# A change to a kernel

A Trainium2 kernel in Tile. Each change is traced through the code before it is run; then its result is given, and at the end why.

## The inputs

From the reference program:

~~~python
D_MODEL = 1024
BATCH = 1
SEQ = 512
DEPTH = 1
GRID_W = 64
CTX_LEN = 256
CTX_CHUNK = 64
N_MOD = 6
EPS = 1e-6
HG_HEADS = 8
HG_HEAD_K = 128
HG_HEAD_V = D_MODEL // HG_HEADS
HG_KEY = HG_HEADS * HG_HEAD_K
HG_VAL = HG_HEADS * HG_HEAD_V
GLA_HEADS = 4
GLA_KEY = D_MODEL // 2
GLA_VAL = D_MODEL
GLA_HEAD_K = GLA_KEY // GLA_HEADS
GLA_HEAD_V = GLA_VAL // GLA_HEADS
GLA_GATE_RANK = 16
GLA_GATE_NORMALIZER = 16.0
IN_SIZES = (HG_KEY, HG_KEY, HG_KEY, HG_VAL, HG_VAL,
            GLA_KEY, GLA_KEY, GLA_VAL, GLA_VAL, GLA_GATE_RANK, GLA_GATE_RANK,
            D_MODEL, D_MODEL)
D_IN = 3 * HG_KEY + 2 * HG_VAL + 2 * GLA_KEY + 2 * GLA_VAL + 2 * GLA_GATE_RANK + 2 * D_MODEL
PEER_HEADS = 8
PEER_N_KEYS = 128
PEER_EXPERTS = PEER_N_KEYS * PEER_N_KEYS
PEER_QUERY_DIM = 256
PEER_SUB_DIM = PEER_QUERY_DIM // 2
PEER_TOPK = 16
PEER_BLOCK = 128
DEPTH_2 = 2
HA = 4
DA = 64
HB = 8
NOPE_B = 64
ROPE_B = 32
V_B = 64
Q_RANK = 256
KV_RANK = 128
HC = 8
KVC = 2
G_C = HC // KVC
def setup_inputs(seed=0):
    out = dict(first_inputs(seed))
    for name, value in second_inputs(seed + 1).items():
        if name != "x":
            out[name + "_2"] = value
    return out
def setup_inputs(seed=0):
    import zlib
    import numpy as np
    out = dict(_drawn_inputs(seed))
    spreads = {}
    factors = {'ctx': 3.703,
     'c_ctx': 5.358,
     'ada_b': 3.591,
     'hgrn_norm_g': 4.377,
     'gla_gk_w': 3.103,
     'gla_gk_b': 8.0,
     'gla_norm_g': 5.253,
     'norm_ffn_g': 8.0,
     'peer_wq': 3.518,
     'peer_k1': 3.608,
     'peer_k2': 3.591,
     'peer_u': 3.932,
     'peer_v': 3.519,
     'g_norm1_2': 8.0,
     'g_diff_2': 8.0,
     'g_cq_2': 8.0,
     'g_ckv_2': 8.0,
     'sink_2': 8.0,
     'b_gate_2': 8.0,
     'g_norm2_2': 6.61,
     'conv_b_2': 7.085,
     'g_final_2': 2.835}
    for name, (base, spread) in spreads.items():
        noise = np.random.default_rng([zlib.crc32(name.encode()), seed]).standard_normal(out[name].shape)
        drawn = base * np.exp(spread * noise) if base else spread * noise
        out[name] = jnp.asarray(drawn.astype(out[name].dtype))
    for name, factor in factors.items():
        out[name] = (out[name] * factor).astype(out[name].dtype)
    return out
~~~

## The kernel

This version passes the check below. Parts that the changes do not touch are left out, as marked.

~~~python
import math
from contextlib import ExitStack
import numpy as np
import concourse.bass as bass
import concourse.tile as tile
from concourse import mybir
from concourse.bass import IndirectOffsetOnAxis
F32 = mybir.dt.float32
F16 = mybir.dt.float16
F32R = mybir.dt.float32r
I32 = mybir.dt.int32
U32 = mybir.dt.uint32
AF = mybir.ActivationFunctionType
OP = mybir.AluOpType
# ... lines 15 to 17 left out
P = 128
D = 1024
T = 512
C = 256
# ... lines 22 to 26 left out
NCH = 8
# ... lines 28 to 35 left out
NSL = 64
# ... lines 37 to 47 left out
    at = 0
# ... lines 49 to 63 left out
def body(tc, I, O, dbg=None):
    nc = tc.nc
    V, S, TE, G, SP = nc.vector, nc.scalar, nc.tensor, nc.gpsimd, nc.sync
    es = ExitStack()
    def pool(name, bufs=1, space=None, side=None, ctx=es):
# ... lines 69 to 78 left out
    wts = pool("wts")
    sm = pool("sm")
# ... lines 81 to 87 left out
        at = VEC[name][0] + i
# ... lines 89 to 102 left out
        raw = wts.tile([P, 1024], F32, tag="wr", name="wr", bufs=NWR)
# ... lines 104 to 121 left out
        V.tensor_tensor(t, y, y, op=OP.mult)
        V.scalar_tensor_tensor(t, t, -0.5, v, op0=OP.mult, op1=OP.mult)
        V.scalar_tensor_tensor(y, t, 1.5, y, op0=OP.add, op1=OP.mult)
    def rsqrt(dst, v, n):
        t = sm.tile([P, 24], F32, tag="rs_t", name="rs_t", bufs=2)[:, :n]
        V.tensor_scalar(t.bitcast(I32), v.bitcast(I32), 1, None, op0=OP.logical_shift_right)
        V.tensor_scalar(dst.bitcast(I32), t.bitcast(I32), -1.0, float(0x5F3759DF), op0=OP.mult, op1=OP.add)
# ... lines 129 to 131 left out
        return sm.tile([P, 16], F32, tag=tag, name=tag, bufs=4)[:, :n]
    def tables():
        return tc.keep_in_program_order(S.preload_act_table_set(LN_EXP)).ins
# ... lines 135 to 142 left out
    class Stat:
        def __init__(self, np_, tag, n):
            self.np, self.tag, self.n, self.acc = np_, tag, n, None
        def add(self, x, scale=1.0, pin=False):
            keep = tc.keep_in_program_order if pin else (lambda i: i)
# ... lines 148 to 153 left out
        def tile(self):
            return self.np.tile([P, self.n], F32, tag=self.tag + "q", name="rR", bufs=1)
# ... lines 156 to 162 left out
    def norm_r(src, n_tok, mm, wk, tag="mm"):
# ... lines 164 to 176 left out
        V.tensor_scalar(t, x, ZMIN, None, op0=OP.max)
# ... lines 178 to 196 left out
    def ada_step(wk, rows, n=1):
        for _ in range(min(n, len(ada_todo))):
            src, bias, dst, i, i0, which = ada_todo.pop()
            raw = wts.tile([P, 1024], F32, tag="wr", name="wa", bufs=NWR)
            SP.dma_start(raw, src[i])
            j, k = (i + i0) // 8, (i + i0) % 8
            for w in which:
                if k == 0:
                    ada_cols[w] = sm.tile([P, 8], F32, tag=f"ac{w}", name="ac", bufs=2)
                junk = wk.tile([P, 1024], mybir.dt.bfloat16, tag="aj", name="aj", bufs=1)
                V.scalar_tensor_tensor(junk, raw, 1.0, rows[w], op0=OP.mult, op1=OP.mult,
                                       accum_out=ada_cols[w][:, k:k + 1])
# ... lines 209 to 214 left out
        V.tensor_scalar(e, t, ZMIN, None, op0=OP.max)
# ... lines 216 to 218 left out
        V.tensor_tensor(t, t, e, op=OP.mult)
# ... lines 220 to 233 left out
    with ExitStack() as e1:
# ... lines 235 to 245 left out
        with ExitStack() as e2:
# ... lines 247 to 270 left out
            def ada_dve(raw, j, k, w):
                junk = wa0.tile([P, 1024], mybir.dt.bfloat16, tag="aj", name="aj", bufs=1)
                col = acol[w][:, j, k:k + 1]
                V.scalar_tensor_tensor(junk, raw, 1.0, rows1[w], op0=OP.mult, op1=OP.mult, accum_out=col)
# ... lines 275 to 338 left out
        wk = pool("wk1", ctx=er)
# ... lines 340 to 436 left out
        def gla_dir(d, lg, sc, kf, q, v, vc, v0, dv, o, first, last):
# ... lines 438 to 495 left out
            for i0 in range(0, NCH, 2):
                j = i0 // 2 % per
                if j == 0:
                    U = [gps.tile([P, 512], F32, tag="g", name="U") for _ in range(2)]
                us = [(i, order[i], U[i % 2][:, j * dv:(j + 1) * dv]) for i in (i0, i0 + 1) if i < NCH - 1]
                for i, c, u in us:
                    TE.matmul(u, kr[c % 2][:, c // 2], v[:, c // 2, v0:v0 + dv], start=True, stop=True)
                for i, c, u in us:
# ... lines 504 to 508 left out
        def head_out(o, gate, gcol, yh):
# ... lines 510 to 512 left out
            for m in range(4):
                junk = wk.tile([P, 256], mybir.dt.bfloat16, tag="hj", name="hj", bufs=1)[:, :dv]
                S.activation(junk, o[m // per][:, m % per * dv:(m % per + 1) * dv], AF.Square, accum_out=ss[:, m:m + 1])
# ... lines 516 to 558 left out
        wk = pool("wk1g", ctx=er)
# ... lines 560 to 566 left out
        for hh, at, n in ((H, 0, T), (HC, T, C)):
# ... lines 568 to 605 left out
        wk = pool("wk1b", ctx=ey)
# ... lines 607 to 659 left out
    sidx = spp.tile([P, NSL], I32, name="sidx")
    sgate = spp.tile([P, NSL], F32, name="sgate")
    sdot = spp.tile([P, NSL], F32, name="sdot")
# ... lines 663 to 665 left out
    def fetch(wk, table, n, bufs):
        t = wk.tile([P, 1024], F32, tag="ut", name="ut", bufs=bufs)
        G.indirect_dma_start(t, None, table, IndirectOffsetOnAxis(ap=sidx[:, n:n + 1], axis=0))
        return t
    NUT = 4
    with ExitStack() as e1:
        mm = pool("mm2", 5, PSUM, ctx=e1)
        gps = pool("g2", 3, PSUM, ctx=e1)
        wk = wk2 = pool("wk2", ctx=e1)
# ... lines 675 to 681 left out
        wk = wk2
# ... lines 683 to 689 left out
        hb = wk.tile([P, 4, T], F16, name="hb")
        iob = wk.tile([P, P, 4], F16, name="iob")
        hrow = rp.tile([P, 1024], F32, name="hrow")
        V.tensor_copy(iob, iota[:, :, None].to_broadcast([P, P, 4]))
        rows = {}
        for (i, j) in RANKS:
            rows[i] = rows.get(i, 0) + 1
        def top16(v_, i_, src, n):
            s2 = wk.tile([P, P], F32, tag="s2", name="s2", bufs=2)[:, :n]
            V.max(v_[:, 0:8], src)
            V.max_index(i_[:, 0:8], v_[:, 0:8], src)
            V.match_replace(s2, v_[:, 0:8], src, -3.0e38)
            V.max(v_[:, 8:16], s2)
            V.max_index(i_[:, 8:16], v_[:, 8:16], s2)
        def router():
            for h in range(8):
                vs, xs = [], []
                for half in range(2):
                    wh, wl = getw(I["wq"][h * 2 + half], P)
                    ps = mm.tile([P, 512], F32, tag="mm", name="pq")
                    for k in range(KT):
                        mm3(ps, wh[:, k], wl[:, k], H[:, 0, k], H[:, 1, k], k == 0, k == KT - 1)
                    q = wk.tile([P, T], F32, tag="q", name="q", bufs=2)
                    S.copy(q, ps)
                    yield 1.2
                    ps = gps.tile([P, 512], F32, tag="g", name="ps")
                    for m in range(4):
                        TE.matmul(ps[:, m * P:(m + 1) * P], q[:, m * P:(m + 1) * P], kk[:, half], start=True, stop=True)
                    s_ = wk.tile([P, 4, P], F32, tag="s", name="s", bufs=2)
                    S.copy(s_.rearrange("p a b -> p (a b)"), ps)
                    v_ = wk.tile([P, 4, 16], F32, tag="v", name="v", bufs=4)
                    i_ = wk.tile([P, 4, 16], U32, tag="i", name="i", bufs=4)
                    for m in range(4):
                        top16(v_[:, m], i_[:, m], s_[:, m], P)
                        if m == 1:
                            yield 3.3
                    x_ = wk.tile([P, 4, 16], F32, tag="x", name="x", bufs=4)
                    if half == 0:
                        V.tensor_scalar(x_, i_, 128.0, None, op0=OP.mult)
                    else:
                        V.tensor_copy(x_, i_)
                    vs.append(v_)
                    xs.append(x_)
                    yield 3.5
                cand = wk.tile([P, 2, 4, NCAND], F32, tag="cand", name="cand", bufs=1)
                for w, src in enumerate((vs, xs)):
                    at = 0
                    for i in range(8):
                        n = rows[i]
                        V.tensor_tensor(cand[:, w, :, at:at + n], src[0][:, :, i:i + 1].to_broadcast([P, 4, n]),
                                        src[1][:, :, 0:n], op=OP.add)
                        at += n
                    V.tensor_tensor(cand[:, w, :, at:at + 8], src[0][:, :, 8:16],
                                    src[1][:, :, 0:1].to_broadcast([P, 4, 8]), op=OP.add)
                    yield 1.6
                tv = wk.tile([P, 4, 16], F32, tag="tv", name="tv", bufs=2)
                ti = wk.tile([P, 4, 16], U32, tag="ti", name="ti", bufs=2)
                for m in range(4):
                    top16(tv[:, m], ti[:, m], cand[:, 0, m], NCAND)
                    if m == 1:
                        yield 2.4
                V.tensor_tensor(gall[:, :, h], tv, tv[:, :, 0:1].to_broadcast([P, 4, 16]), op=OP.subtract)
                tf = wk.tile([P, 4, 16], F32, tag="tf", name="tf", bufs=2)
                V.tensor_copy(tf, ti)
                yield 2.8
                for hf in range(4):
                    eq = wk.tile([P, 16, NCAND], F32, tag="eq", name="eq", bufs=1)
                    V.tensor_tensor(eq, iota[:, None, :NCAND].to_broadcast([P, 16, NCAND]),
                                    tf[:, hf, :, None].to_broadcast([P, 16, NCAND]), op=OP.is_equal)
                    V.tensor_tensor(eq, eq, cand[:, 1, hf, None, :].to_broadcast([P, 16, NCAND]), op=OP.mult)
                    V.tensor_reduce(eall[:, hf, h * 16:(h + 1) * 16], eq, axis=AX.X, op=OP.add)
                    yield 3.0
                own(sidx[:, h * 8:h * 8 + 8], eall[:, 3, h * 16:h * 16 + 16].rearrange("p (s i) -> p s i", s=2))
                ready[0] += 8
            S.activation(gall, gall, AF.Exp)
            gs = wk.tile([P, 4, 8], F32, name="gs")
            V.tensor_reduce(gs, gall, axis=AX.X, op=OP.add)
            V.reciprocal(gs, gs)
            for m in range(4):
                V.tensor_tensor(gall[:, m], gall[:, m], gs[:, m, :, None].to_broadcast([P, 8, 16]), op=OP.mult)
# ... lines 770 to 779 stand in the diff
                tp = gps.tile([P, 512], F32, tag="g", name="tpg")
                for m in range(4):
                    TE.transpose(tp[:, m * P:(m + 1) * P], src[:, m], ident)
                S.activation(abg, tp, AF.Copy, scale=2.0 ** 15) if w == 2 else S.copy(hb[:, w], tp)
            S.copy(hb[:, 2], abg)
            V.tensor_tensor(hb[:, 3], abg, hb[:, 2], op=OP.subtract)
            yield 0.7
            for tb in range(DT // TB):
                stg = wk.tile([P, P, TB], F32, tag="stg", name="stg", bufs=2)
                for t4 in range(TB // 4):
                    t = tb * TB + t4 * 4
                    oh = wk.tile([P, 4, P, 4], F16, tag="oh", name="oh", bufs=2)
                    for i in (0, 2):
                        V.tensor_tensor(oh[:, i:i + 2], (oh[:, 0] if i else iob)[:, None].to_broadcast([P, 2, P, 4]),
                                        hb[:, i:i + 2, None, t:t + 4].to_broadcast([P, 2, P, 4]),
                                        op=OP.mult if i else OP.is_equal)
                    ps = gps.tile([P, 512], F32, tag="g", name="pg").rearrange("p (t a) -> p t a", t=4)
                    for j in range(4):
                        for i in range(2):
                            TE.matmul(ps[:, j], oh[:, 1, :, j], oh[:, 2 + i, :, j], start=i == 0, stop=i == 1)
                    S.activation(stg[:, :, t4 * 4:t4 * 4 + 4], ps.rearrange("p t a -> p a t"), AF.Copy, scale=2.0 ** -15)
                    yield 1.4
                SP.dma_start(Gd[tb], stg.rearrange("p a t -> p (a t)"))
        def own_dots():
            hf = wk.tile([P, KT, 2, NS], F32, tag="oh", name="hf", bufs=2)
            V.tensor_tensor(hf, r32(H[:, 0, :, None, DT:]).to_broadcast([P, KT, 2, NS]),
                            r32(H[:, 1, :, None, DT:]).to_broadcast([P, KT, 2, NS]), op=OP.add)
            for i in range(2):
                ps = gps.tile([P, 512], F32, tag="g", name="tph2")
                for k in range(4):
                    TE.transpose(ps[:, k * P:(k + 1) * P], hf[:, 4 * i + k].rearrange("p s t -> p (s t)"), ident)
                S.copy(hrow[:, i * 512:i * 512 + 512], ps)
            yield 1.2
            us, LAG = [], 3
            for n in range(NSL + LAG):
                if n < NSL:
# ... lines 816 to 823 stand in the diff
        lane, mine = router(), own_dots()
        WORK = 8 * 36.2 + 4.7 + 1.4 * DT / 4 + 1.3 * NSL
        spent = n_own = 0.0
        Hd = H[:, :, :, :DT]
        first = [(mm.tile([P, 512], F32, tag="mm", name="pu")[:, :DT], *w) for w in preu]
        mm_tiles(first, Hd)
        for a in range(P):
            if first:
                ps = first.pop(0)[0]
            else:
                wh, wl = getw(I["peer_u"][a], P)
                ps = mm.tile([P, 512], F32, tag="mm", name="pu")[:, :DT]
                mm_tiles([(ps, wh, wl)], Hd)
            t = gl.tile([P, DT], F32, tag="gel", name="gel", bufs=4)
            S.activation(t, ps, AF.Gelu)
            SP.dma_start(geld[a // GA, :, a % GA], t)
            if a % 8 in (1, 4, 6):
                ada_step(wk, rows2)
            while spent < WORK * min(1.0, (a + 1) / 122.0):
                c = next(lane, None)
                m = None
                if n_own == 0 or (n_own <= ready[0] and n_own < (NSL + 1) * (spent - 60.0) / (WORK - 90.0)):
                    m = next(mine, None)
                    n_own += 1
                if c is None and m is None:
                    m = next(mine, None)
                    n_own += 1
                    if m is None:
                        break
                spent += (c or 0.0) + (m or 0.0)
        for _ in lane:
            pass
        for _ in mine:
            pass
        S.activation(sdot, sdot, AF.Gelu)
        V.tensor_tensor(sgate, sgate, sdot, op=OP.mult)
    hd = pool("hd", 1, DRAM).tile([KT, P, T], F32, name="hd")
    hcd = pool("hcd", 1, DRAM).tile([KT, P, C], F32, name="hcd")
    gd2 = pool("gd2", 1, DRAM).tile([24, P, N2], F32, name="gd2")
    ehc = ExitStack()
    HC = pool("hcp", side="right", ctx=ehc).tile([P, KT, C], F32, name="HC")
    SP.dma_start(HC, I["ctx2T"])
    en = ExitStack()
    nv = pool("nv2", side="right", ctx=en)
    nps = pool("nps2", 2, PSUM, ctx=en)
    cs2 = pool("cs2")
    cb = cs2.tile([P, 4, T], F32, name="cb")
    SP.dma_start(cb, I["cb"])
    maskr = cs2.tile([P, 3, P], F32R, name="maskr")
    S.copy(maskr[:, 0], ident)
    S.copy(maskr[:, 1], ca[:, CA["wprev"]:CA["wprev"] + 128])
    S.copy(maskr[:, 2], ca[:, CA["wnext"]:CA["wnext"] + 128])
    def mod_ctx(l, HC, RC, wk):
        eu = ExitStack()
        UC = pool(f"uc{l}", ctx=eu).tile([P, 2, KT, C], F32R, name=f"UC{l}")
        def fill():
            A = modA(None, "g_norm1", l * 8, mod2[l], 1, 1, f"An{l}1")
            norm_apply(HC, RC(), A, mod2[l][:, 0, :, 1], UC, wk)
        return eu, UC, fill
    eu, UC, fill = mod_ctx(0, HC, lambda: stc.rms(nps, "n"), nv)
    with ExitStack() as e1:
        mm = pool("mm2b", 6, PSUM, ctx=e1)
        wk = pool("wk3", ctx=e1)
        stc, st1, st2 = Stat(nv, "c", C), Stat(nv, "x", T), Stat(nv, "y", T)
        ys = wk.tile([P, 1024], F32, name="ys")
        LAG = 3
        vs, n_own = [], 0
        for g in range(NG):
            W = []
            GL = 4
            for a0 in range(0, GA, GL):
                gt = wk.tile([P, DT // TB, GL, TB], F32, tag="gt", name="gt", bufs=2)
                at = (g * GA + a0) * TB
                G.dma_start(gt.rearrange("p t a x -> p t (a x)"),
                             Gd[:, :, at:at + GL * TB].rearrange("t b x -> b t x"))
                ge = wk.tile([P, GL, DT], F32, tag="ge", name="ge", bufs=3)
                G.dma_start(ge, geld[g, :, a0:a0 + GL])
                for a in range(GL):
                    t3 = ge[:, a].rearrange("p (t x) -> p t x", x=TB)
                    V.tensor_tensor(t3, t3, gt[:, :, a], op=OP.mult)
                    w_ = wk.tile([P, 2, DT], F32R, tag="W", name="W", bufs=NW)
                    split(w_[:, 0], w_[:, 1], ge[:, a])
                    W.append(w_)
            for j in range(KT):
                wh, wl = getw(I["peer_v"][g * KT + j], P)
                ps = mm.tile([P, 512], F32, tag="mm", name="pvv")[:, :DT]
                for a in range(GA):
                    mm3(ps, wh[:, a], wl[:, a], W[a][:, 0], W[a][:, 1], a == 0, a == GA - 1)
                V.scalar_tensor_tensor(X[:, j, :DT], ps, mod1[:, 5, j, 0:1], X[:, j, :DT], op0=OP.mult, op1=OP.add)
                while n_own < NSL + LAG and n_own < (NSL + LAG) * (g * KT + j + 1) / ((NG - 2) * KT):
                    if n_own < NSL:
                        vs.append(fetch(wk, I["peer_vr"], n_own, LAG))
# ... lines 916 to 924 stand in the diff
                        yps = mm.tile([P, 512], F32, tag="mm", name="yps")
                        for k in range(4):
                            TE.transpose(yps[:, k * P:(k + 1) * P], ys[:, (j + k) * P:(j + k + 1) * P], ident)
                    for i in range(2):
                        at = j % 4 * P + i * NS
                        V.scalar_tensor_tensor(X[:, j, DT:], yps[:, at:at + NS], mod1[:, 5, j, 0:1], X[:, j, DT:],
                                               op0=OP.mult, op1=OP.add)
                if g == NG - 2:
                    stc.add(HC[:, j], pin=True)
                if g == NG - 1 and j == 2:
                    fill()
                if g == NG - 1:
                    st1.add(X[:, j])
                    st2.add(X[:, j], cv("final_g", j))
    assert len(ada_todo) == 48
    dump("x2", X)
    if dbg and dbg.get("stop") == 2:
        ehx.close()
        es.close()
        return
    pre2 = []
    def mod_lat(l, eu, HX, RX, GX, wk):
        pre2.extend(getw(I[f"w2_{l}"][i], P) for i in range(3))
        U = pool(f"u{l}", ctx=eu).tile([P, 2, KT, T], F32R, name=f"U{l}")
        A = modA(None, "g_norm1", l * 8, mod2[l], 1, 0, f"An{l}0")
        if GX is not None:
            V.tensor_tensor(A, A, GX, op=OP.mult)
        norm_apply(HX, RX(), A, mod2[l][:, 0, :, 0], U, wk)
        return U
    sums = []
    def r_first():
        sums.extend(st.sums(nps, "n") for st in (st1, st2))
        R = st2.tile()
        t = tables()
        V.tensor_scalar(R, sums[0], EPS / D, EPS * EPS, op0=OP.mult, op1=OP.add)
        V.scalar_tensor_tensor(R, sums[1], 1.0 / D, R, op0=OP.mult, op1=OP.add)
        power(R, R, after=t)
        return R
    U = mod_lat(0, eu, X, r_first, cv("final_g", 0, 8), nv)
    R = st1.tile()
    power(R, sums[0], 1.0 / D, eps)
    for k in range(KT):
        V.scalar_tensor_tensor(X[:, k], X[:, k], cv("final_g", k), R, op0=OP.mult, op1=OP.mult)
        SP.dma_start(hd[k], X[:, k])
        SP.dma_start(hcd[k], HC[:, k])
    dump("x3", X)
    en.close()
    HX = X
    for l in range(2):
        ctxq = l == 0
        NQ = N2 if ctxq else T
        QO = C if ctxq else 0
        wn = [0]
        w2 = I[f"w2_{l}"]
        def next2():
            wn[0] += 1
            return pre2.pop(0) if pre2 else w2[wn[0] - 1]
        M2 = mod2[l]
        ehc.close()
        ehx.close()
        yd = pool(f"yd{l}", 1, DRAM).tile([3, 4, P, NQ], F32, name=f"yd{l}")
        ea = ExitStack()
        tps = pool(f"tp5{l}", 1, PSUM, ctx=ea)
        ops_ = pool(f"op{l}", 1, PSUM, ctx=ea)
        mm = pool(f"mm5{l}", 2, PSUM, ctx=ea)
        sps = pool(f"sp{l}", 2, PSUM, ctx=ea)
        wk = pool(f"wk6{l}", side="right", ctx=ea)
        NP, NV = (9, 6) if ctxq else (11, 7)
        qnd = pool(f"qnd{l}", 1, DRAM, ctx=ea).tile([4, P, 2, NQ], F32R, name=f"qnd{l}")
        qrd = pool(f"qrd{l}", 1, DRAM, ctx=ea).tile([2, P, 2, NQ], F32R, name=f"qrd{l}")
        knd = pool(f"knd{l}", 1, DRAM, ctx=ea).tile([4, P, 2, N2], F32R, name=f"knd{l}")
        krd = pool(f"krd{l}", 1, DRAM, ctx=ea).tile([32, 2, N2], F32R, name=f"krd{l}")
        vbd = pool(f"vbd{l}", 1, DRAM, ctx=ea).tile([6, P, 512], F32, name=f"vbd{l}")
        kcd = pool(f"kcd{l}", 1, DRAM, ctx=ea).tile([P, 2, N2], F32R, name=f"kcd{l}")
        qcd = pool(f"qcd{l}", 1, DRAM, ctx=ea).tile([4, 2, P, NQ], F32R, name=f"qcd{l}")
        vcd = pool(f"vcd{l}", 1, DRAM, ctx=ea).tile([P, 6, P], F32, name=f"vcd{l}")
        def projT(src, lat=True, ctx=True, M=P, F=1024):
            wh, wl = src if isinstance(src, tuple) else getw(src, M, F)
            out = []
            for on, uu, n in ((lat, U, T), (ctx, UC, C)):
# ... lines 1005 to 1045 left out
        def softmax(sp, nk, sink=None):
# ... lines 1047 to 1052 left out
            S.activation(pt[:, :nk], sp[:, :nk], AF.Exp, scale=-1.0, bias=mn, accum_out=z)
# ... lines 1054 to 1309 left out
        for bi, (q0, m) in enumerate(blocks):
# ... lines 1311 to 1314 left out
            for g in range(2):
                ws = []
                for r in range(4):
# ... lines 1318 to 1332 left out
                    i_ = g * 4 + r
                    p_, rz = softmax(sp, nk, (cv("sink", l * 8 + i_), nsink[:, i_:i_ + 1]))
# ... lines 1335 to 1349 left out
        if dbg and f"ya{l}" in dbg and f"yw{l}" in dbg:
            for i_, nm_ in enumerate(("ya", "yb", "yw")):
                for k in range(4):
                    SP.dma_start(dbg[f"{nm_}{l}"][:, k], yd[i_, k, :, QO:])
# ... lines 1354 to 1399 left out
        us = {}
        if ctxq:
            us[1] = pool(f"fc{l}", side="right", ctx=ef).tile([P, 2, KT, C], F32R, name=f"U2{l}1")
        def ffn_in(w):
            A = modA(None, "g_norm2", l * 8, M2, 4, w, f"Af{l}{w}")
            norm_apply(HC if w else HX, sts[w].rms(nps, "n"), A, M2[:, 3, :, w], us[w], nv)
# ... lines 1406 to 1419 left out
        with ExitStack() as e2:
            pref = [getw(I[f"up_{l}"][i], P) for i in range(NPF[l])]
            us[0] = pool(f"f{l}", ctx=e2).tile([P, 2, KT, T], F32R, name=f"U2{l}0")
# ... lines 1423 to 1431 left out
            for i, t_ in enumerate(toks):
                mm_tiles([(pp[i], *w) for pp, w in zip(first, pref)], us[t_[3]])
            def up_pair(f):
                ab = []
# ... lines 1436 to 1438 left out
                for half in range(2):
# ... lines 1440 to 1444 left out
                    for t_, ps in zip(toks, pps[half]):
                        mm_tiles([(ps, *w_)], us[t_[3]])
                for half in range(2):
# ... lines 1448 to 1456 left out
                    ab.append(t)
                S.activation(ab[0], ab[0], AF.Silu)
                V.tensor_tensor(ab[0], ab[0], ab[1], op=OP.mult)
                hd_ = wk.tile([P, 2, NQ], F32R, tag="hid", name="hid", bufs=GRP[0] + LEAD)
                split(hd_[:, 0], hd_[:, 1], ab[0])
# ... lines 1462 to 1483 left out
        if ctxq:
# ... lines 1485 to 1487 left out
            U = mod_lat(1, eu, HX, lambda: sts[0].rms(nps, "n"), None, nv)
# ... lines 1489 to 1521 left out
        at, n = VEC[name]
# ... lines 1523 to 1604 left out
        at = np.cumsum([0, 512, 512, 512, 256, 128, 32, 512, 128, 128])
# ... lines 1606 to 1665 left out
~~~

## The check

Each version is built for the chip and then run in the instruction-level simulator with its race detector on. The run must end, and the outputs must be finite and agree with the reference within bounds. A version can fail by a data race, a semaphore race, a deadlock, NaN or inf, wrong values, a read of memory that it has not written, or a refusal by the build. The simulator fills memory that was never written with NaN and refuses most reads of bytes that still belong to an earlier tile. Tile gives a tile its slot at its first write; tiles of one tag take their slots in the order in which the code first writes them, while other ready work may be reordered; a deadlock over slots is found when the kernel is built. The race detector takes semaphore waits and drains, with what follows from them, as order. Queue order serves between TensorE's matmuls and transposes, except in the row-tile case below; on another engine it does not order a compute instruction's write after an earlier compute instruction's read, whatever the distance. It also counts as data races, when nothing orders them, two engines on one PSUM bank and 32-partition quadrant, reads included; two matmuls from different row tiles of one tiling mode into one bank and quadrant; and two Pool instructions in which different Q7 cores both read or both write the same 16 partitions, the cores being counted from each operand's start partition. A wait on an engine's compute instruction covers its earlier compute instructions. Most reads of SBUF or PSUM bytes last written under another tensor's name are refused, padding included.

## Change 1, to the kernel above

~~~diff
--- before.py
+++ after.py
@@ -770,10 +770,10 @@
             own(sgate.rearrange("p (h i) -> p h i", i=8), gall[:, 3].rearrange("p h (s i) -> p s h i", s=2))
             ei = wk.tile([P, 4, P], F32, tag="s", name="ei", bufs=2).bitcast(I32)
             V.tensor_copy(ei, eall)
-            ab = wk.tile([P, 2, 4, P], I32, tag="ut", name="ab", bufs=NUT)
+            ab = wk.tile([P, 2, 4, P], I32, tag="oh", name="ab", bufs=2)
             V.tensor_scalar(ab[:, 0], ei, 7, None, op0=OP.logical_shift_right)
             V.tensor_scalar(ab[:, 1], ei, 127, None, op0=OP.bitwise_and)
-            abf = wk.tile([P, 2, 4, P], F32, tag="ut", name="abf", bufs=NUT)
+            abf = wk.tile([P, 2, 4, P], F32, tag="oh", name="abf", bufs=2)
             V.tensor_copy(abf, ab)
             yield 4.0
             for w, src in enumerate((abf[:, 0], abf[:, 1], gall.rearrange("p m h i -> p m (h i)"))):
@@ -816,8 +816,8 @@
                     us.append(fetch(wk, I["peer_ur"], n, NUT))
                 if n >= LAG:
                     junk = wk.tile([P, 1024], mybir.dt.bfloat16, tag="aj", name="aj", bufs=1)
-                    V.scalar_tensor_tensor(junk, us[n - LAG], 1.0, hrow, op0=OP.mult, op1=OP.mult,
-                                           accum_out=sdot[:, n - LAG:n - LAG + 1])
+                    tc.keep_in_program_order(V.scalar_tensor_tensor(
+                        junk, us[n - LAG], 1.0, hrow, op0=OP.mult, op1=OP.mult, accum_out=sdot[:, n - LAG:n - LAG + 1]))
                 yield 1.3 if n >= LAG else 0.0
         NG, GA = 16, 8
         ready = [0]
@@ -916,9 +916,10 @@
                     if n_own >= LAG:
                         n = n_own - LAG
                         if n == 0:
-                            V.tensor_scalar(ys, vs[n], sgate[:, n:n + 1], None, op0=OP.mult)
+                            i_ = V.tensor_scalar(ys, vs[n], sgate[:, n:n + 1], None, op0=OP.mult)
                         else:
-                            V.scalar_tensor_tensor(ys, vs[n], sgate[:, n:n + 1], ys, op0=OP.mult, op1=OP.add)
+                            i_ = V.scalar_tensor_tensor(ys, vs[n], sgate[:, n:n + 1], ys, op0=OP.mult, op1=OP.add)
+                        tc.keep_in_program_order(i_)
                     n_own += 1
                 if g == NG - 2:
                     if j % 4 == 0:
~~~

### Trace

1. The diff, hunk by hunk.
 - Hunk 1 (`router`): `ab` and `abf`, both `[P, 2, 4, P]` of 4 bytes, leave tag `ut` (NUT = 4 slots) for tag `oh` (2 slots) of `wk2`.
 - Hunk 2 (`own_dots`): the dot of `us[n - LAG]` with `hrow` into `junk` and a column of `sdot` is wrapped in `tc.keep_in_program_order`. Operands are the same.
 - Hunk 3 (expert loop of `wk3`): the two forms of the `ys` update are kept in `i_`, which is passed to `tc.keep_in_program_order`. Tag `ut` there has `LAG` = 3 slots.

2. Sizes in tag `oh`. `oh` is 4·128·4 fp16 = 4096 bytes per partition. `hf` is `[P, KT, 2, NS]` fp32; with KT = 8 and two halves of NS = 64 tokens (DT = 384, 128 own tokens) it is 8·2·64·4 = 4096. `ab` and `abf` are 2·4·128·4 = 4096. All four users ask for `bufs=2`, so the tag does not grow. `ut` keeps 4 slots of 4096 for `fetch`. No space grows.

3. Does the order of first writes in `oh` close a cycle over two slots? At a = 0 the loop calls `next(lane)`, then `n_own == 0` lets `next(mine)` run, which writes `hf` before its first yield. That is slot 0. `hf` is read by eight `TE.transpose` calls, all emitted before `yield 1.2`.
 - `ab` comes after all eight heads and takes slot 1, never used before.
 - `abf` takes slot 0, after the `hf` transposes, which stand far earlier in the code.
 - The first `oh` tile takes slot 1. The last reader of `ab` is `V.tensor_copy(abf, ab)`, earlier.
 - The second `oh` takes slot 0 after the transposes of `abf[:, 0]` and `abf[:, 1]`, which are emitted before the `for tb` loop.
 - Later `oh` tiles alternate behind the matmuls of two steps before, as they did.
 Every release depends only on instructions that come earlier in the code, so the rotation closes even in strict program order.

4. Are bytes read under a stale name? `ab[:, 0]` and `ab[:, 1]` together write all 4096 bytes before the copy reads them. `abf` is written whole by that copy. Each `oh` has `oh[:, 0:2]` and then `oh[:, 2:4]` written before the matmuls read, and the second write reads only `oh[:, 0]`, just written. Nothing of an earlier tenant is read. The crossings between VectorE and TensorE on these slots are tracked per tile, so each gets a semaphore.

5. What did the old `ut` placement mean, and does the dot loop now hold under a fixed VectorE order? At iteration n the fetch of n is emitted first and then the dot of n − 3.
 - n = 0, 1, 2: fetches fill slots 0, 1, 2 with no dot.
 - n = 3: fetch 3 fills slot 3, then dot 0 reads slot 0.
 - n = 4: fetch 4 needs slot 0, freed by dot 0 at n = 3, which is earlier.
 - n = 30: fetch 30 needs slot 2 of tile 26, read by dot 26 at n = 29.
 - n = 63: fetch 63 needs tile 59, read at n = 62. n = 64 to 66 only drain dots 61 to 63.
 Four slots against a lag of three are valid in strict order. Between two resumptions three fetched tiles are alive, so two more tiles in `ut` would have needed a slot whose dot comes later on the same engine. That pair is what hunk 1 takes away, so this conflict does not arise.

6. Can a pinned dot stand behind a VectorE instruction that needs it? VectorE work emitted earlier includes the router's, `ada_step`'s and any done for the weights. `own` writes `sidx` columns of a head before `ready[0] += 8`. Resumption k of `mine` does n = k − 1 and needs `n_own <= ready[0]`, so n = 8 waits until the second head is out. The fetch therefore reads written indices. `junk` under tag `aj` has one slot, written by `ada_step` and by the dots, all on VectorE, each tile released by its own single instruction. The router's tiles `v`, `x` (4 slots, two per head), `s`, `tv`, `ti` and `tf` (2), and `cand` and `eq` (1) are freed by earlier consumers. None of the earlier VectorE instructions printed waits on a later dot.

7. The `ys` loop is tighter: three slots against a lag of three. At `n_own` = 3 the code appends `fetch(wk, I["peer_vr"], n_own, LAG)`, which needs the slot of `vs[0]`. The reader of `vs[0]` is the `ys` update emitted just after this fetch. Is that a deadlock now that the update is pinned? The fetch is a Pool DMA and the update is on VectorE. Update 0 needs `vs[0]` and `sgate`, both from earlier instructions, and not fetch 3. No VectorE instruction stands between the fetch and the update, so an order kept on VectorE puts update 0 behind work emitted before fetch 3 only.
 - Middle, `n_own` = 30: fetch 30 waits for update 27; update 27 needs fetch 27 and update 26.
 - Last, `n_own` = 63: fetch 63 waits for update 60, which needs fetch 60. 64 to 66 only update.
 The chain is fetch n → update n → fetch n + 3, with no return edge. Only an order across engines would put update 0 after fetch 3 and close a cycle.

8. Which of the two does the code suggest? `tables()` wraps `S.preload_act_table_set(LN_EXP)`, a ScalarE instruction whose place matters among ScalarE's own activations, since the active table set serves what follows on that engine (the Trainium skill's ScalarE page puts a load before the activations that need it). That fits an order within one engine. The helper's body is not printed, so this remains the one open risk.

9. Could earlier VectorE work in the `wk3` loop hang on a later fetch? The `gt` and `ge` loads share the Pool queue with the fetches. Their slots (2 and 3) are freed by `V.tensor_tensor` and `split` instructions emitted earlier. A fetch that waits for its slot waits for one update, whose needs are all earlier; the `gt` load of a later g comes behind it without being needed by it. The updates run at most one per j, since 67 / 112 < 1, and the last one is emitted at g = 13, j = 7, before g = 14 transposes `ys`. That closes.

10. Values and legality. Arithmetic, engines and operands of the wrapped instructions do not change. `i_` is bound in `body`, while `router` and `top16` have their own `i_`, and the debug loop rebinds it. The return value of an instruction builder is already passed to the same helper in `tables`. A pin adds order and removes no semaphore, so it opens no race.

11. Weighing. The riskiest new access is `abf` in the slot of `hf`, closed by the `hf` transposes emitted before `yield 1.2`. The riskiest order is the pinned `ys` update against `fetch(..., LAG)`, closed by the two being on different engines. The forecast is a pass, with a build-time slot deadlock as what remains if the pin reaches across engines.

Verdict before the run: it passes the check (chance of passing: 86 in 100).

### Result

The version passed the check. It also gave the right result on a Trainium2 chip.

## Why change 1 passed

A near version deadlocked:

~~~text
DeadlockException: Deadlock detected!
Tile hb_27608 (needed by I-27609, InstTensorScalarPtr from kernel.py::1084) is waiting for a slot of tag 'hb' (without tag= or offset=, a tile's tag is its name) of pool 'sm' (bufs=4); all of that tag's slots are held by hb_27360, hb_27422, hb_27484, hb_27546.
Tile abf_12955 (needed by I-12956, InstTensorCopy from kernel.py::777) is waiting for a slot of tag 'ut' of pool 'wk2' (bufs=4); all of that tag's slots are held by ab_12952, ut_12762, ut_12844, ut_12898.
[cut]
~~~

From that version to this one:

~~~diff
--- before.py
+++ after.py
@@ -771,8 +771,8 @@
             ei = wk.tile([P, 4, P], F32, tag="s", name="ei", bufs=2).bitcast(I32)
             V.tensor_copy(ei, eall)
-            ab = wk.tile([P, 2, 4, P], I32, tag="ut", name="ab", bufs=NUT)
+            ab = wk.tile([P, 2, 4, P], I32, tag="oh", name="ab", bufs=2)
             V.tensor_scalar(ab[:, 0], ei, 7, None, op0=OP.logical_shift_right)
             V.tensor_scalar(ab[:, 1], ei, 127, None, op0=OP.bitwise_and)
-            abf = wk.tile([P, 2, 4, P], F32, tag="ut", name="abf", bufs=NUT)
+            abf = wk.tile([P, 2, 4, P], F32, tag="oh", name="abf", bufs=2)
             V.tensor_copy(abf, ab)
             yield 4.0
~~~

The easiest break is a slot order in `ut`. `own_dots` fetches tile n before it emits the dot of tile n - 3, with `LAG` = 3 and four slots, so between its resumptions three fetched tiles wait for dots that come later in the code. The router's two temporaries, written between resumptions, would then be a fourth and a fifth tile.

The near version's message shows this: `abf_12955`, needed by an `InstTensorCopy`, waits for a slot of `ut` held by `ab_12952`, `ut_12762`, `ut_12844` and `ut_12898`. `ab` is read by that same copy. The fetched tiles are likely freed only by dots that `tc.keep_in_program_order` keeps behind earlier VectorE work, the copy included. The `hb_27608` line is likely a later waiter.

The rule comes from the message and the code: a write cannot wait for a slot whose reader is kept behind that write.

The line that keeps it right is `abf = wk.tile([P, 2, 4, P], F32, tag="oh", name="abf", bufs=2)`, with `ab` beside it. In `oh` only one of the two slots had been taken before, by `hf`, whose transposes come before `yield 1.2`, so `ab` and `abf` need no later instruction. `ut` keeps four slots for fetches, and fetch 4 needs only dot 0, emitted with n = 3.

The trace in hindsight. Step 5 decided it: three fetched tiles plus two temporaries against four slots is the near version's message. Step 3 closed the new place.

Step 2 is false in "(DT = 384, 128 own tokens)": `X[:, j, DT:]` takes `yps[:, at:at + NS]`, so T - DT = NS = 64 and DT = 448; the 2 in `hf` is a broadcast of the same 64 tokens. Its 4096 bytes stand.

Step 9 is false in "g = 13, j = 7": at index 110, 67·111/112 = 66.4 exceeds 66, so the last update is at g = 13, j = 6; at j = 7 the test is 67 < 67.

Step 8 guessed at the reach of the unprinted helper. The pass settles the doubt of steps 7 and 11: the pinned `ys` update did not deadlock against `fetch(..., LAG)`.

To carry over. When instructions are pinned in program order, count for each tag they free the tiles alive when another writer of that tag comes between fetch and reader. A temporary sharing the tag must not need a slot whose pinned reader is kept behind the temporary's write.
